# A change to a kernel

A Trainium2 kernel in Tile. Each change is traced through the code before it is run; then its result is given, and at the end why.

## The inputs

From the reference program:

~~~python
D_MODEL = 1024
BATCH = 1
SEQ = 256
DEPTH = 2
N_MIXERS = 2
N_META = 16
D_FF = 2816
CONV_WIDTH = 3
HEAD_DIM = 64
V_DIM = 2 * HEAD_DIM
N_HEADS = D_MODEL // (2 * HEAD_DIM)
ROT_DIM = HEAD_DIM // 4
ROPE_THETA = 500000.0
Q_BLOCK = 128
FRONT_PAD = Q_BLOCK - N_META
N_CONV_LAYERS = (DEPTH + N_MIXERS - 1) // N_MIXERS
N_ATTN_LAYERS = DEPTH // N_MIXERS
NORM_EPS = 1e-6
SUBLN_EPS = 1e-5
NEG_INF = -1e30
DEPTH_2 = 1
HEAD_DIM_2 = 128
DSA_HEADS = 4
MOBA_HEADS = 4
IDX_HEADS = 8
IDX_DIM = 64
DSA_TOPK_MAX = 256
MOBA_BLOCK = 256
MOBA_TOPK = 3
D_FF_2 = -(-8 * D_MODEL // 768) * 256
ROPE_THETA_2 = 10000.0
EPS = 1e-6
NEG = -1e30
DSA_Q_BLOCK = 128
MOBA_Q_BLOCK = 32
DSA_W = DSA_HEADS * HEAD_DIM_2
MOBA_W = MOBA_HEADS * HEAD_DIM_2
IN_SIZES = (DSA_W, DSA_W, DSA_W, IDX_HEADS * IDX_DIM, IDX_DIM, IDX_HEADS,
            MOBA_W, MOBA_W, MOBA_W, D_MODEL, D_MODEL)
IN_W = sum(IN_SIZES)
N_MOD = 6
_drawn_inputs = setup_inputs
def setup_inputs(seed=0):
    out = dict(first_inputs(seed))
    for name, value in second_inputs(seed + 1).items():
        if name != "x":
            out[name + "_2"] = value
    return out
def setup_inputs(seed=0):
    import zlib
    import numpy as np
    out = dict(_drawn_inputs(seed))
    spreads = {}
    factors = {'attn_subln_g': 4.648,
     'ln_ffn2': 3.121,
     'b_mod_2': 3.16,
     'g_mix_norm_2': 8.0,
     'g_ffn_norm_2': 6.875,
     'g_q_dsa_2': 8.0,
     'g_k_dsa_2': 8.0,
     'g_q_moba_2': 8.0,
     'g_k_moba_2': 8.0}
    for name, (base, spread) in spreads.items():
        noise = np.random.default_rng([zlib.crc32(name.encode()), seed]).standard_normal(out[name].shape)
        drawn = base * np.exp(spread * noise) if base else spread * noise
        out[name] = __import__('jax').numpy.asarray(drawn.astype(out[name].dtype))
    for name, factor in factors.items():
        out[name] = (out[name] * factor).astype(out[name].dtype)
    return out
~~~

## The kernel

This version passes the check below. Parts that the changes do not touch are left out, as marked.

~~~python
import math
from contextlib import ExitStack
import numpy as np
import concourse.bass as bass
import concourse.tile as tile
from concourse import mybir
from concourse._compat import with_exitstack
F32 = mybir.dt.float32
F32R = mybir.dt.float32r
BF = mybir.dt.bfloat16
AF = mybir.ActivationFunctionType
ALU = mybir.AluOpType
AX = mybir.AxisListType
D = 1024
DT = D // 128
SEQ = 256
META = 16
TOK = SEQ + META
# ... lines 19 to 21 left out
EPS = 1e-6
# ... lines 23 to 39 left out
def a_order(kind):
    ncols, kts, first = A_STAGES[kind]
# ... lines 42 to 51 left out
def a_depth(kind, c):
    kts = A_STAGES[kind][1]
    return kts[c % len(kts)]
A_STAGES = {
    "gu": (2 * FT, (DT,), 4),
    "down": (DT, (FT,), 1),
    "conv_in": (3 * DT, (DT,), 4),
    "conv_out": (DT, (DT,), 2),
# ... lines 60 to 72 stand in the diff
    if kind == "b2":
        return B_UNITS + 1
    return len(a_order(kind)) // 16
STD_UNITS = sum(stage_units(k) for k, _ in SEQUENCE) - 1
@with_exitstack
def block_kernel(ctx, tc, a, out):
    nc = tc.nc
    V, S, G, P = nc.vector, nc.scalar, nc.gpsimd, nc.tensor
    const = ctx.enter_context(tc.tile_pool(name="const", bufs=1))
    wp = ctx.enter_context(tc.tile_pool(name="wp", bufs=LOOK + 1))
    big = ctx.enter_context(tc.tile_pool(name="big", bufs=1))
    sc = ctx.enter_context(tc.tile_pool(name="sc", bufs=2))
    sm = ctx.enter_context(tc.tile_pool(name="sm", bufs=4))
    pp = ctx.enter_context(tc.tile_pool(name="pp", bufs=8, space=bass.MemoryType.PSUM))
    ctx.enter_context(tc.manual_schedule())
    def bank(name="bank"):
        return pp.tile([128, 512], F32, tag="ps", name=name)
    cols = const.tile([128, NCOLS], F32, name="cols")
    ident = const.tile([128, 128], F32, name="ident")
    identb = const.tile([128, 128], BF, name="identb")
    ones = const.tile([128, 1], F32, name="ones")
    half = const.tile([128, 4], F32, name="half")
    tri = const.tile([128, 128], F32, name="tri")
    trib = const.tile([128, 128], BF, name="trib")
    h = const.tile([128, DT, TOK], F32, name="h")
    warm = const.tile([128, 256], F32R, name="warm")
# ... lines 99 to 104 stand in the diff
    nc.sync.dma_start(cols, a["cols"])
    loads = []
    stage_base = []
    u = 0
    std = 0
    nmod = 0
# ... lines 111 to 117 stand in the diff
                std += 1
            u += 1
            if kind == "down" and i in (0, 1, 2, 4, 5, 6) and nmod < 24:
                loads.append(("m", nmod, nmod))
                nmod += 1
    raws = {}
    st = {"dma": 0, "use": 0, "part": 0, "slot": 0, "lo": None}
    whi, wlo = {}, {}
    macc = {}
    csil = const.tile([128, DT], F32, name="csil")
    def push_dma(to=None):
        while st["dma"] < len(loads) and st["dma"] < st["use"] + RAW:
            i = st["dma"]
            kind, _, src = loads[i]
            r = wp.tile([128, 2048], F32, tag="raw", name="raw", bufs=RAW)
# ... lines 133 to 146 left out
    def later(d, fn):
        seq[0] += 1
        pending.append((st["slot"] + d, seq[0], fn))
    def mod_finish(j):
        acc = macc.pop(j)
        def go():
            p = bank("pmod")
            for i in range(2):
                P.transpose(p[:, i * 128:(i + 1) * 128], acc[:, 0, i * 128:(i + 1) * 128], ident)
            for i in range(2):
                S.activation(p[:, i * 128:(i + 1) * 128], p[:, i * 128:(i + 1) * 128], AF.Copy,
                             accum_out=modT[:, 2 * j + i:2 * j + i + 1])
            G.tensor_tensor(modT[:, 2 * j:2 * j + 2], modT[:, 2 * j:2 * j + 2], col("bmod", 2 * j, 2), op=ALU.add)
# ... lines 160 to 170 left out
    def split_part(limit):
# ... lines 172 to 174 left out
        kind, uu, _ = loads[st["use"]]
# ... lines 176 to 179 left out
        if kind == "m":
            if part == 0:
                macc[uu] = sc.tile([128, 2, 256], F32, tag="macc", name="macc")
# ... lines 183 to 196 left out
        if part == 0:
            whi[uu] = wp.tile([128, 2048], F32R, tag="whi", name="whi")
            wlo[uu] = wp.tile([128, 2048], F32R, tag="wlo", name="wlo")
        s = slice(part * n // np_, (part + 1) * n // np_)
        hi, lo = whi[uu], wlo[uu]
# ... lines 202 to 204 left out
        def go():
            V.tensor_tensor(lo[:, s], r[:, s], hi[:, s], op=ALU.subtract)
            if last:
                advance()
# ... lines 209 to 215 left out
    def slot(quiet=False):
        st["slot"] += 1
        g = st["slot"]
        due = sorted(p for p in pending if p[0] <= g)
        for p in due:
            pending.remove(p)
            p[2]()
        if quiet or g % 4:
            return
        uu, off = divmod(g, 16)
        nxt = loads[st["use"]] if st["use"] < len(loads) else None
        if off in (4, 12):
            if not (nxt and nxt[0] == "m"):
                split_part(uu + LOOK)
        elif nxt and (nxt[0] == "m" or nxt[1] < uu + LOOK):
            split_part(uu + LOOK)
    def flush():
        while pending:
            pending.sort()
            pending.pop(0)[2]()
    def ready(uu):
        while st["use"] < len(loads) and (loads[st["use"]][0] == "m" or loads[st["use"]][1] <= uu):
            if loads[st["use"]][0] == "m" and uu in whi:
                break
            split_part(uu)
    def mm3(p, wh, wl, xh, xl, first, last):
        P.matmul(p, lhsT=wh, rhs=xh, start=first, stop=False)
        P.matmul(p, lhsT=wh, rhs=xl, start=False, stop=False)
        P.matmul(p, lhsT=wl, rhs=xh, start=False, stop=last)
    def stage_a(si, xh, xl, n_of, done, tail=None):
        kind, _ = SEQUENCE[si]
        order = a_order(kind)
        base = stage_base[si]
        ps = {}
        late = []
        for i, (c, k) in enumerate(order):
            kt = a_depth(kind, c)
            uu, j = base + i // 16, i % 16
# ... lines 254 to 276 left out
    OFFS = {TOK: ((0, 0, 16), (16, 16, 128), (144, 144, 128)), SEQ: ((0, 0, 128), (128, 128, 128))}
    def keep_warm(n):
        p = bank("pwarm")
        for _ in range(n):
            P.matmul(p[:, 0:256], lhsT=warm[:, 0:128], rhs=warm, start=True, stop=True)
    def col_sums(p, t, T, first, last):
        for j, (o, _, _) in enumerate(OFFS[T]):
            P.matmul(p[:, j:j + 1], lhsT=t[:, o:o + 128], rhs=ones, start=first and j == 0,
                     stop=last and j == len(OFFS[T]) - 1, skip_group_check=True)
    def stat_fin(p, T, scale, eps):
        n = len(OFFS[T])
        v = sm.tile([128, 4], F32, tag="stv", name="stv")
        V.tensor_scalar(v[:, :n], p[:, :n], scale, eps, op0=ALU.mult, op1=ALU.add)
        r = sm.tile([128, 4], F32, tag="str", name="str")
        G.tensor_tensor(r[:, :n], v[:, :n], half[:, :n], op=ALU.pow)
        return r
    def stat_cols(parts, T, scale, eps):
        p = bank("pst")
        for i, t in enumerate(parts):
            col_sums(p, t, T, i == 0, i == len(parts) - 1)
        return stat_fin(p, T, scale, eps)
    def stat_bcast(r, T):
        p = bank("pbc")
        for j, (_, d, _) in enumerate(OFFS[T]):
            P.transpose(p[:, d:d + 128], r[:, j:j + 1].to_broadcast([128, 128]), ident)
        return p
    def split_xk(xh, xl, hv, k, gname):
        S.activation(xh[:, k], hv[:, k], AF.Copy, scale=col(gname, k))
        V.scalar_tensor_tensor(xl[:, k], hv[:, k], col(gname, k), xh[:, k], op0=ALU.mult, op1=ALU.subtract)
    def square_into(acc, hv, k, T, eng):
        if k == 0:
            S.activation(acc[:, :T], hv[:, 0], AF.Square)
        else:
            q = sc.tile([128, TOK], F32, tag="sq", name="sq", bufs=3)
            S.activation(q[:, :T], hv[:, k], AF.Square)
# ... lines 312 to 317 stand in the diff
        X = {}
        def done(c, p):
            if c == 0:
                S.activation(acc[:, :T], p[:, :T], AF.Square)
            else:
                q = sc.tile([128, TOK], F32, tag="sq", name="sq", bufs=3)
                S.activation(q[:, :T], p[:, :T], AF.Square)
                if c == DT - 1:
                    X["q"] = q
                    V.tensor_scalar(fg[:, c], p[:, :T], pcol(c), None, op0=ALU.mult)
                    return
                later(2, lambda: V.tensor_tensor(acc[:, :T], acc[:, :T], q[:, :T], op=ALU.add))
            S.activation(fg[:, c], p[:, :T], AF.Copy, scale=pcol(c))
# ... lines 331 to 337 stand in the diff
            keep_warm(9)
            r = stat_fin(X["p"], T, 1.0 / D, EPS)
            pb = stat_bcast(r, T)
            keep_warm(12)
# ... lines 342 to 394 stand in the diff
            S.activation(b[:, :T], p[:, :T], AF.Copy)
            R["b"] = b
            if need_r2:
# ... lines 398 to 404 stand in the diff
        return lambda c, k, xh, xl: (xh[:, k], xl[:, k], T)
    def split_out(dh, dl, z, scale=None):
        if scale is None:
            S.activation(dh, z, AF.Copy)
            V.tensor_tensor(dl, z, dh, op=ALU.subtract)
# ... lines 410 to 421 stand in the diff
            if c % 2 == 0:
                keep[m] = p
                return
# ... lines 425 to 445 stand in the diff
    G.memset(ones, 1.0)
    wz = sc.tile([128, 256], F32, tag="gs", name="wz")
    G.memset(wz, 0.0)
    V.tensor_copy(warm, wz)
    S.activation(csil, col("c", 0, DT), AF.Silu)
    nc.gpsimd.dma_start(ident, a["ident"])
    nc.gpsimd.dma_start(tri, a["tri"])
    xh = big.tile([128, DT, TOK], F32R, tag="xh", name="xh")
    xl = big.tile([128, DT, TOK], F32R, tag="xl", name="xl")
    for k in range(DT):
        split_xk(xh, xl, h, k, "f100")
# ... lines 457 to 459 left out
    for k in range(DT):
        square_into(a0, h, k, TOK, G)
        if k % 2:
            split_part(1)
    R = deferred(a0, TOK)
    G.tensor_copy(identb, ident)
    G.tensor_copy(trib, tri)
    for l in range(2):
        for i, p_ in enumerate(("f1", "mx", "f2")):
            G.tensor_scalar(post[:, l, i], col(f"{p_}{l}1", 0, DT), 1.0 if p_ == "mx" else 0.5, None, op0=ALU.mult)
    def pcol(l, i):
# ... lines 471 to 477 stand in the diff
    zh, zl = z2[:, 0], z2[:, 1]
    keep = {}
    def conv_done(c, p):
        m = c // 3
# ... lines 482 to 485 left out
        t = sc.tile([128, TOK], F32, tag="gs", name="cv")
        uu_ = sc.tile([128, TOK], F32, tag="us", name="uu")
        y = sc.tile([128, TOK], F32, tag="sg", name="yy")
        b = sc.tile([128, TOK], F32, tag="pn", name="bb", bufs=3)
        V.tensor_tensor(t, pc_[:, :TOK], R["b2"], op=ALU.mult)
        V.tensor_tensor(uu_, px_[:, :TOK], t, op=ALU.mult)
        S.activation(y, uu_, AF.Copy, scale=col("cw2", m))
        V.tensor_tensor(b, pb_[:, :TOK], R["b"], op=ALU.mult)
        later(2, lambda: conv2(m, y, uu_, b))
    def conv2(m, y, uu_, b):
        V.scalar_tensor_tensor(y[:, 1:], uu_[:, :TOK - 1], col("cw1", m), y[:, 1:], op0=ALU.mult, op1=ALU.add)
        V.scalar_tensor_tensor(y[:, 2:], uu_[:, :TOK - 2], col("cw0", m), y[:, 2:], op0=ALU.mult, op1=ALU.add)
        V.tensor_tensor(y, b, y, op=ALU.mult)
        S.activation(zh[:, m], y, AF.Copy)
        later(2, lambda: V.tensor_tensor(zl[:, m], y, zh[:, m], op=ALU.subtract))
    stage_a(2, xh, xl, plain(TOK), conv_done)
# ... lines 502 to 514 stand in the diff
    tabs = mx.tile([128, 6, TOK], F32, name="tabs")
    rot, rr = tabs[:, 0:2], tabs[:, 2:6]
    nc.gpsimd.dma_start(rot, a["rot"])
# ... lines 518 to 522 left out
    def attn_consts():
        t = at2.tile([128, 64], F32, tag="l64", name="l64")
        l2 = sm.tile([128, 4], F32, tag="l2", name="l2")
# ... lines 526 to 530 left out
        V.tensor_tensor(l2[:, 0:1], l2[:, 3:4], l2[:, 2:3], op=ALU.subtract)
        V.tensor_scalar(lamc, l2[:, 0:1], -LAMBDA_INIT, None, op0=ALU.add)
        V.tensor_scalar(subg, col("sub"), 1.0 - LAMBDA_INIT, None, op0=ALU.mult)
# ... lines 534 to 538 left out
    def head(hd):
        X = {}
# ... lines 541 to 554 left out
            vr = sc.tile([128, TOK], F32, tag="gs", name="vr")
# ... lines 556 to 571 left out
        def s_sc(c):
# ... lines 573 to 575 left out
            if c == 0:
                X["mx"] = sm.tile([128, 4], F32, tag="mx", name="mx")
                X["sum"] = sm.tile([128, 4], F32, tag="sum", name="sum")
                X["e"] = at2.tile([128, 2, 144 + 272], F32, tag="ee", name="ee")
# ... lines 580 to 607 left out
        def s_pv():
# ... lines 609 to 615 left out
            q = sc.tile([128, TOK], F32, tag="sq", name="sq", bufs=3)
# ... lines 617 to 624 left out
            for j in range(2):
                S.activation(o[:, j * 128:(j + 1) * 128], p[:, j * 128:(j + 1) * 128], AF.Copy,
                             scale=r[:, j:j + 1])
# ... lines 628 to 633 left out
        def got(i, p):
            later(1, lambda: (s_q, s_k, s_v)[i](p))
            if i == 2:
                when = (6, 10, 12, 20, 32, 39, 47) if hd < HEADS - 1 else (5, 7, 9, 15, 23, 29, 37)
                for d, f in zip(when, (s_vt, lambda: s_sc(0), lambda: s_sc(1), s_a, s_at, s_pv, s_ot)):
                    later(d, f)
        return got
    heads = {}
    def qkv_done(c, p):
        hd, i = divmod(c, 3)
# ... lines 644 to 646 left out
    def qkv_n(c, k, xh_, xl_):
        if c % 3 == 0:
            return xh_[:, k, META:], xl_[:, k, META:], SEQ
        return xh_[:, k], xl_[:, k], TOK
    stage_a(8, xh, xl, qkv_n, qkv_done)
    hx = h[:, :, META:]
# ... lines 653 to 692 stand in the diff
    at2 = sp.enter_context(tc.tile_pool(name="b2s", bufs=2))
    pre = mx.tile([128, 10, 128], F32, tag="bra", name="pre")
    rot2 = pre[:, 0:4].rearrange("p (f c) d -> p f c d", f=2)
    grow = pre[:, 4:8]
    roti = pre[:, 8:10].rearrange("p f (c d) -> p f c d", c=2)
    kiT = mx.tile([128, SEQ], F32, name="kiT")
    wi = mx.tile([128, 2, 8], F32, name="wi")
# ... lines 700 to 714 stand in the diff
    oh, ol = o2[:, 0], o2[:, 1]
    def idx_rope(dst, src, nh, c):
        n = nh * 64
        ck = roti[:, 0, c][:, None, :].to_broadcast([128, nh, 64])
        t = sc.tile([128, 256], F32, tag="gs", name="it")
# ... lines 720 to 722 left out
        t2 = sc.tile([128, 256], F32, tag="us", name="it2")
        d4 = t2[:, :n].rearrange("p (h f d) -> p h f d", f=2, d=32)
        for f in range(2):
            sk = roti[:, 1, c, 32 * f:32 * f + 32][:, None, :].to_broadcast([128, nh, 32])
            V.tensor_tensor(d4[:, :, f], s4[:, :, 1 - f], sk, op=ALU.mult)
        V.tensor_tensor(dst, t[:, :n], t2[:, :n], op=ALU.add)
    def qi_done(uq, c, p):
        t = at2.tile([128, 256], F32, tag="os", name="qr")
        idx_rope(t, p[:, 0:256], 4, c)
        def tr():
            q = bank("pqi")
            for j in range(2):
                P.transpose(q[:, j * 128:(j + 1) * 128], t[:, j * 128:(j + 1) * 128], ident)
            S.activation(qiT[:, 2 * uq:2 * uq + 2, c * 128:(c + 1) * 128],
                         q[:, 0:256].rearrange("p (j t) -> p j t", j=2), AF.Copy)
# ... lines 738 to 751 stand in the diff
        V.tensor_scalar(wi[:, c], p[:, 64:72], IDX_SCALE, None, op0=ALU.mult)
        G.tensor_copy(t[:, 1], t[:, 0])
        def tr():
            q = bank("pki")
            P.transpose(q[:, 0:128], t.rearrange("p a d -> p (a d)"), ident)
            S.activation(kiT[:, c * 128:(c + 1) * 128], q[:, 0:128], AF.Copy)
        later(6, tr)
        later(12 + 6 * c, lambda: idx_scores(c))
    accs = {}
    def idx_scores(c):
        n = 128 * (c + 1)
        acc = sc.tile([128, TOK], F32, tag=("rb", "rb2")[c], name="iacc", bufs=1)
        accs[c] = acc
        def pair(j):
            for b in range(2):
                p = bank("pix")
                P.matmul(p[:, 0:n], lhsT=qiT[64 * b:64 * b + 64, j, c * 128:(c + 1) * 128],
                         rhs=kiT[64 * b:64 * b + 64, 0:n], start=True, stop=True)
                r = sc.tile([128, TOK], F32, tag="sq", name="ir", bufs=3)
                S.activation(r[:, :n], p[:, :n], AF.Relu)
                w = wi[:, c, 2 * j + b:2 * j + b + 1]
                if j == 0 and b == 0:
                    V.tensor_scalar(acc[:, :n], r[:, :n], w, None, op0=ALU.mult)
                else:
                    V.scalar_tensor_tensor(acc[:, :n], r[:, :n], w, acc[:, :n], op0=ALU.mult, op1=ALU.add)
        for j in range(4):
            later(1 + 3 * j + c, lambda j=j: pair(j))
        later(14 + 3 * c, lambda: topk(c))
    def topk(c):
        n = 128 * (c + 1)
        acc = accs.pop(c)
# ... lines 783 to 794 left out
            t = sc.tile([128, TOK], F32, tag="sq", name="tm", bufs=3)
# ... lines 796 to 802 left out
    def qk_done(gi, dst, c, p):
        q = sc.tile([128, TOK], F32, tag="sq", name="sq", bufs=3)
# ... lines 805 to 811 left out
        def ro():
            t = sc.tile([128, 256], F32, tag="gs", name="qn")
# ... lines 814 to 816 left out
            t2 = sc.tile([128, 256], F32, tag="us", name="qt2")
# ... lines 818 to 826 left out
            def tr():
# ... lines 828 to 834 left out
    def b_head(hd, q, k, v, dsa):
        X = {}
# ... lines 837 to 853 left out
        def s_n():
            e = X["e"]
            r = sm.tile([128, 2], F32, tag="rcp", name="rc2")
            V.reciprocal(r, X["su"])
            for c, s in ((0, slice(0, 128)), (1, slice(128, 384))):
                V.tensor_scalar(e[:, s], e[:, s], r[:, c:c + 1], None, op0=ALU.mult)
        def s_t():
            p = bank("pbt")
            for j in range(3):
                P.transpose(p[:, j * 128:(j + 1) * 128], X["e"][:, j * 128:(j + 1) * 128], ident)
            t = at2.tile([128, 384], F32, tag="ee", name="et2")
            S.activation(t, p[:, 0:384], AF.Copy)
            X["t"] = t
        def s_pv():
            p = bank("pbo")
            P.matmul(p[:, 0:256], lhsT=v[:, 0], rhs=X["t"][:, 0:256], start=True, stop=False)
            P.matmul(p[:, 128:256], lhsT=v[:, 1], rhs=X["t"][:, 256:384], start=False, stop=True)
            split_out(oh[:, hd], ol[:, hd], p[:, 0:256])
        return s_sc, s_n, s_t, s_pv
# ... lines 873 to 886 stand in the diff
                key = (n[0], bu)
                if c == 0:
                    XT[key] = at2.tile([128, 2, SEQ], F32, tag=n[0] + "T", name=n[0] + "T")
                qk_done(2 * br + (n[0] == "k"), XT[key], c, p)
            else:
                if c == 0:
                    XT["v", bu] = at2.tile([128, 2, 2, 128], F32, tag="vT", name="vT")
                v = XT["v", bu]
                S.activation(v[:, :, c], p[:, 0:256].rearrange("p (h d) -> p h d", h=2), AF.Copy)
                if c == 1:
                    k_, q_ = XT["k", bu - 2], XT["q", bu - 1]
                    hp = (bu - 3) // 3
                    for i in range(2):
                        wait = 10 if br else 14
                        steps = b_head(2 * hp + i, q_[:, i], k_[:, i], v[:, i], br == 0)
# ... lines 902 to 1001 stand in the diff
    return w.reshape(k // 128, 128, n // 128, 128)
def _pack(kind, cols):
    t = np.stack([cols[c][k] for c, k in a_order(kind)])
    return np.ascontiguousarray(t.reshape(-1, 16, 128, 128).transpose(0, 2, 1, 3)).reshape(-1, 128, 2048)
def _col_list(w):
    t = _tiles(w)
    return [t[:, :, c, :] for c in range(t.shape[2])]
def _interleave(*ws):
    ls = [_col_list(w) for w in ws]
    return [l[i] for i in range(len(ls[0])) for l in ls]
# ... lines 1012 to 1017 left out
def _arrays(i):
    A = {}
    h = np.concatenate([i["meta_tokens"], i["x"][0]], axis=0)
# ... lines 1021 to 1038 left out
    co, si = _rope(TOK, 16, 500000.0)
# ... lines 1040 to 1047 left out
    def table(dim):
        c_, s_ = _rope(SEQ, dim, 10000.0)
# ... lines 1050 to 1057 left out
    seg = [w2[:, off[j]:off[j + 1]] for j in range(11)]
    A["wk"] = _b_unit(np.concatenate([seg[4], seg[5]], axis=1))
    def gu(w):
        return _pack("gu", _interleave(w[:, :DFF], w[:, DFF:]))
    def ffn(w1, w2_):
        return [gu(w1), _pack("down", _col_list(w2_))]
    cin = i["conv_w_in"][0]
    qkv = i["attn_w_qkv"][0]
    qi = seg[3].reshape(2, 4, 128, 2, 256).transpose(0, 2, 1, 3, 4).reshape(2, 128, 2048)
    bu = [qi]
    for q, k, v in ((0, 1, 2), (6, 7, 8)):
        for j in range(2):
            for s in (k, q, v):
                bu.append(_b_unit(seg[s][:, 256 * j:256 * (j + 1)])[None])
    W = []
    W += ffn(i["ffn1_w_gu"][0], i["ffn1_w_down"][0])
    W += [_pack("conv_in", _interleave(cin[:, :D], cin[:, D:2 * D], cin[:, 2 * D:]))]
    W += [_pack("conv_out", _col_list(i["conv_w_out"][0]))]
    W += ffn(i["ffn2_w_gu"][0], i["ffn2_w_down"][0])
    W += ffn(i["ffn1_w_gu"][1], i["ffn1_w_down"][1])
# ... lines 1078 to 1086 stand in the diff
    assert A["w"].shape[0] == STD_UNITS
    wm = i["w_mod_2"][0]
    A["wmod"] = np.ascontiguousarray(wm.reshape(DT, 128, 24, 256).transpose(2, 1, 0, 3)).reshape(24, 128, 2048)
    return A
def kernel(**inputs):
# ... lines 1092 to 1095 left out
    aps = {n[3:]: nc.dram_tensor(n, v.shape, mybir.dt.from_np(v.dtype), kind="ExternalInput").ap()
           for n, v in arrays.items()}
    out = nc.dram_tensor("out_dram", (DT, 128, SEQ), F32, kind="ExternalOutput").ap()
# ... lines 1099 to 1102 left out
    return np.ascontiguousarray(got.reshape(D, SEQ).T).reshape(1, SEQ, D)
~~~

## The check

Each version is built for the chip and then run in the instruction-level simulator with its race detector on. The run must end, and the outputs must be finite and agree with the reference within bounds. A version can fail by a data race, a semaphore race, a deadlock, NaN or inf, wrong values, a read of memory that it has not written, or a refusal by the build. The simulator fills memory that was never written with NaN and refuses most reads of bytes that still belong to an earlier tile. Tile gives a tile its slot at its first write; tiles of one tag take their slots in the order in which the code first writes them, while other ready work may be reordered; a deadlock over slots is found when the kernel is built.

## Change 1, to the kernel above

~~~diff
--- before.py
+++ after.py
@@ -60,13 +60,14 @@
     "qkv": (3 * DT, (DT,), 4),
     "o": (DT, (DT,), 6),
     "bra": (DT, (4,), 1),
-    "merge": (3 * DT, (DT, DT, 4), 1),
+    "gpre": (4, (DT,), 4),
+    "merge": (2 + 3 * (DT - 2), (4, 4) + (DT, DT, 4) * (DT - 2), 1),
     "out2": (DT, (DT,), 2),
 }
 SEQUENCE = [
     ("gu", "f1_0"), ("down", "f1_0"), ("conv_in", "cin"), ("conv_out", "cout"), ("gu", "f2_0"), ("down", "f2_0"),
     ("gu", "f1_1"), ("down", "f1_1"), ("qkv", "qkv"), ("o", "o"), ("gu", "f2_1"), ("down", "f2_1"),
-    ("b2", "in2"), ("bra", "bra"), ("merge", "merge"), ("out2", "out2"), ("gu", "ff_2"), ("down", "ff_2"),
+    ("gpre", "gpre"), ("b2", "in2"), ("bra", "bra"), ("merge", "merge"), ("out2", "out2"), ("gu", "ff_2"), ("down", "ff_2"),
 ]
 B_UNITS = 14
 def stage_units(kind):
@@ -99,6 +100,8 @@
     modT = const.tile([128, 48], F32, name="modT")
     lamc = const.tile([128, 1], F32, name="lamc")
     post = const.tile([128, 2, 3, DT], F32, name="post")
+    def gain(name):
+        return lambda k: col(name, k)
     def col(name, j=0, n=1):
         o = COLS[name][0]
         return cols[:, o + j:o + j + n]
@@ -111,7 +114,7 @@
     for kind, _ in SEQUENCE:
         stage_base.append(u)
         for i in range(stage_units(kind)):
-            if kind == "b2" and i == 2:
+            if kind == "b2" and i == 0:
                 loads.append(("k", u, 0))
             else:
                 loads.append(("w", u, std))
@@ -312,6 +315,15 @@
             eng.tensor_tensor(acc[:, :T], acc[:, :T], q[:, :T], op=ALU.add)
     def new_acc():
         return sc.tile([128, TOK], F32, tag="acc", name="acc")
+    def new_x(T, shift=None):
+        n = T + (2 if shift is not None else 0)
+        xh = big.tile([128, DT, n], F32R, tag="xh", name="xh")
+        xl = big.tile([128, DT, n], F32R, tag="xl", name="xl")
+        if shift is not None:
+            sb = shift[:, :, None].to_broadcast([128, DT, 2])
+            S.activation(xh[:, :, T:n], sb, AF.Copy)
+            V.tensor_tensor(xl[:, :, T:n], sb, xh[:, :, T:n], op=ALU.subtract)
+        return xh, xl
     def postnorm_evac(T, pcol):
         fg = big.tile([128, DT, T], F32, tag="fg", name="fg")
         acc = new_acc()
@@ -331,7 +343,7 @@
         def tail():
             X["p"] = bank("pst")
             col_sums(X["p"], acc, T, True, False)
-        def finish(hv, gname, need_r2=False):
+        def finish(hv, gcol, need_r2=False, shift=None):
             flush()
             keep_warm(4)
             col_sums(X["p"], X["q"], T, False, True)
@@ -342,53 +354,40 @@
             rs = sc.tile([128, TOK], F32, tag="rs", name="rs", bufs=1)
             V.tensor_tensor(fg[:, 0], fg[:, 0], pb[:, :T], op=ALU.mult)
             S.activation(rs[:, :T], pb[:, :T], AF.Copy)
-            xh = big.tile([128, DT, T], F32R, tag="xh", name="xh") if gname else None
-            xl = big.tile([128, DT, T], F32R, tag="xl", name="xl") if gname else None
+            xh, xl = new_x(T, shift)
             nd = 3
             for k in range(nd, DT):
                 G.tensor_tensor(fg[:, k], fg[:, k], rs[:, :T], op=ALU.mult)
             a2 = new_acc()
-            def hi(k):
-                if gname:
-                    S.activation(xh[:, k], hv[:, k], AF.Copy, scale=col(gname, k))
             def lo(k):
-                if gname:
-                    V.scalar_tensor_tensor(xl[:, k], hv[:, k], col(gname, k), xh[:, k], op0=ALU.mult,
-                                           op1=ALU.subtract)
-            def square(k):
-                if gname:
-                    square_into(a2, hv, k, T, G)
-                else:
-                    if k < 5:
-                        square_into(a2, hv, k, T, V)
-                        return
-                    if k == 5:
-                        col_sums(X["p2"], a2, T, True, False)
-                    q = sc.tile([128, TOK], F32, tag="sq", name="sq", bufs=3)
-                    S.activation(q[:, :T], hv[:, k], AF.Square)
-                    col_sums(X["p2"], q, T, False, k == DT - 1)
-            if not gname:
-                X["p2"] = bank("pst")
+                V.scalar_tensor_tensor(xl[:, k, :T], hv[:, k], gcol(k), xh[:, k, :T], op0=ALU.mult, op1=ALU.subtract)
             for k in range(DT):
                 if 0 < k < nd:
                     V.tensor_tensor(fg[:, k], fg[:, k], rs[:, :T], op=ALU.mult)
                 V.tensor_tensor(hv[:, k], hv[:, k], fg[:, k], op=ALU.add)
-                hi(k)
+                S.activation(xh[:, k, :T], hv[:, k], AF.Copy, scale=gcol(k))
                 if k >= 1:
                     lo(k - 1)
                     if k >= 2:
-                        square(k - 2)
+                        square_into(a2, hv, k - 2, T, G)
             lo(DT - 1)
-            square(DT - 2)
-            square(DT - 1)
-            if not gname:
-                return X["p2"]
+            square_into(a2, hv, DT - 2, T, G)
+            square_into(a2, hv, DT - 1, T, G)
             return xh, xl, deferred(a2, T, need_r2)
         return done, tail, finish
     def deferred(acc, T, need_r2=False):
         R = {}
         def go():
-            R["col"] = stat_cols([acc], T, 1.0 / D, EPS)
+            p = bank("pst")
+            n = len(OFFS[T])
+            v = sm.tile([128, 4], F32, tag="stv", name="stv")
+            for j, (o, _, _) in enumerate(OFFS[T]):
+                P.transpose(p[:, j * 128:(j + 1) * 128], acc[:, o:o + 128], ident)
+            V.tensor_reduce(v[:, :n], p[:, :n * 128].rearrange("p (j f) -> p j f", j=n), axis=AX.X, op=ALU.add)
+            G.tensor_scalar(v[:, :n], v[:, :n], 1.0 / D, EPS, op0=ALU.mult, op1=ALU.add)
+            r = sm.tile([128, 4], F32, tag="str", name="str")
+            G.tensor_tensor(r[:, :n], v[:, :n], half[:, :n], op=ALU.pow)
+            R["col"] = r
         def go2():
             p = stat_bcast(R["col"], T)
             b = sc.tile([128, TOK], F32, tag="rb", name="rb", bufs=1)
@@ -398,7 +397,7 @@
                 b2 = sc.tile([128, TOK], F32, tag="rb2", name="rb2", bufs=1)
                 V.tensor_tensor(b2[:, :T], b[:, :T], b[:, :T], op=ALU.mult)
                 R["b2"] = b2
-        later(24, go)
+        later(23, go)
         later(29, go2)
         return R
     def plain(T):
@@ -410,12 +409,12 @@
         else:
             S.activation(dh, z, AF.Copy, scale=scale)
             V.scalar_tensor_tensor(dl, z, scale, dh, op0=ALU.mult, op1=ALU.subtract)
-    def ffn(si, xh, xl, T, R, done2, tail2=None):
+    def ffn(si, xh, xl, T, R, done2, tail2=None, shift=False):
         with tc.tile_pool(name="ffn", bufs=1) as fp:
             ah = fp.tile([128, FT, TOK], F32R, name="ah")
             al = fp.tile([128, FT, TOK], F32R, name="al")
-            ffn_body(si, xh, xl, T, R, done2, tail2, ah, al)
-    def ffn_body(si, xh, xl, T, R, done2, tail2, ah, al):
+            ffn_body(si, xh, xl, T, R, done2, tail2, shift, ah, al)
+    def ffn_body(si, xh, xl, T, R, done2, tail2, shift, ah, al):
         keep = {}
         def done(c, p):
             m = c // 2
@@ -425,21 +424,27 @@
             pg, pu = keep.pop(m), p
             s = sc.tile([128, TOK], F32, tag="sg", name="sg")
             u_ = sc.tile([128, TOK], F32, tag="us", name="us")
-            if R is not None:
-                g_ = sc.tile([128, TOK], F32, tag="gs", name="gs")
-                V.tensor_tensor(g_[:, :T], pg[:, :T], R["b"][:, :T], op=ALU.mult)
+            g_ = sc.tile([128, TOK], F32, tag="gs", name="gs")
+            V.tensor_tensor(g_[:, :T], pg[:, :T], R["b"][:, :T], op=ALU.mult)
+            if shift:
+                b = sm.tile([128, 2], F32, tag="bias", name="bias")
+                V.tensor_copy(b[:, 0:1], pg[:, T:T + 1])
+                V.tensor_copy(b[:, 1:2], pu[:, T:T + 1])
+                S.activation(s[:, :T], g_[:, :T], AF.Silu, bias=b[:, 0:1])
+            else:
                 S.activation(s[:, :T], g_[:, :T], AF.Silu)
-                V.tensor_tensor(u_[:, :T], pu[:, :T], R["b"][:, :T], op=ALU.mult)
-            else:
-                S.activation(s[:, :T], pg[:, :T], AF.Silu)
+            V.tensor_tensor(u_[:, :T], pu[:, :T], R["b"][:, :T], op=ALU.mult)
             def e1():
-                V.tensor_tensor(u_[:, :T], s[:, :T], u_[:, :T] if R is not None else pu[:, :T], op=ALU.mult)
+                if shift:
+                    V.scalar_tensor_tensor(u_[:, :T], u_[:, :T], b[:, 1:2], s[:, :T], op0=ALU.add, op1=ALU.mult)
+                else:
+                    V.tensor_tensor(u_[:, :T], s[:, :T], u_[:, :T], op=ALU.mult)
                 S.activation(ah[:, m, :T], u_[:, :T], AF.Copy)
             def e2():
                 V.tensor_tensor(al[:, m, :T], u_[:, :T], ah[:, m, :T], op=ALU.subtract)
             later(2, e1)
             later(5, e2)
-        stage_a(si, xh, xl, plain(T), done)
+        stage_a(si, xh, xl, plain(T + (2 if shift else 0)), done)
         stage_a(si + 1, ah, al, lambda c, k, xh_, xl_: (xh_[:, k, :T], xl_[:, k, :T], T), done2, tail2)
     push_dma()
     G.memset(half, -0.5)
@@ -471,7 +476,7 @@
         return lambda c: post[:, l, i, c:c + 1]
     done, tail, finish = postnorm_evac(TOK, pcol(0, 0))
     ffn(0, xh, xl, TOK, R, done, tail)
-    xh, xl, R = finish(h, "mx00", need_r2=True)
+    xh, xl, R = finish(h, gain("mx00"), need_r2=True)
     mp = ctx.enter_context(ExitStack())
     mx = mp.enter_context(tc.tile_pool(name="conv", bufs=1))
     z2 = mx.tile([128, 2, DT, TOK], F32R, name="z2")
@@ -502,13 +507,13 @@
     done, tail, finish = postnorm_evac(TOK, pcol(0, 1))
     stage_a(3, zh, zl, plain(TOK), done, tail)
     mp.close()
-    xh, xl, R = finish(h, "f200")
+    xh, xl, R = finish(h, gain("f200"))
     done, tail, finish = postnorm_evac(TOK, pcol(0, 2))
     ffn(4, xh, xl, TOK, R, done, tail)
-    xh, xl, R = finish(h, "f110")
+    xh, xl, R = finish(h, gain("f110"))
     done, tail, finish = postnorm_evac(TOK, pcol(1, 0))
     ffn(6, xh, xl, TOK, R, done, tail)
-    xh, xl, R = finish(h, "mx10")
+    xh, xl, R = finish(h, gain("mx10"))
     mp = ctx.enter_context(ExitStack())
     mx = mp.enter_context(tc.tile_pool(name="attn", bufs=1))
     at2 = mp.enter_context(tc.tile_pool(name="attn2", bufs=2))
@@ -653,40 +658,38 @@
     done, tail, finish = postnorm_evac(SEQ, pcol(1, 1))
     stage_a(9, zh, zl, plain(SEQ), done, tail)
     mp.close()
-    xh, xl, R = finish(hx, "f210")
+    xh, xl, R = finish(hx, gain("f210"))
     done, tail, finish = postnorm_evac(SEQ, pcol(1, 2))
     ffn(10, xh, xl, SEQ, R, done, tail)
-    pst2 = finish(hx, None)
     def mod(i, k=0, n=1):
         return modT[:, 8 * i + k:8 * i + k + n]
     gsc = const.tile([128, 2, DT], F32, name="gsc")
     for i, (m, g) in enumerate(((1, "gm"), (4, "gf"))):
         V.scalar_tensor_tensor(gsc[:, i], mod(m, 0, DT), 1.0, col(g, 0, DT), op0=ALU.add, op1=ALU.mult)
-    def modnorm(i, pst):
-        keep_warm(9)
-        r = stat_fin(pst, SEQ, 1.0 / D, EPS)
-        pb = stat_bcast(r, SEQ)
-        keep_warm(12)
-        rs = sc.tile([128, TOK], F32, tag="rs", name="rs", bufs=1)
-        xh = big.tile([128, DT, SEQ], F32R, tag="xh", name="xh")
-        xl = big.tile([128, DT, SEQ], F32R, tag="xl", name="xl")
+    xh, xl, R = finish(hx, lambda k: gsc[:, 0, k:k + 1], shift=mod(0, 0, DT))
+    ga = [sc.tile([128, 2, SEQ], F32, tag="macc", name="ga") for _ in range(2)]
+    def gate_pre(c, p):
+        def go():
+            b = sm.tile([128, 2], F32, tag="bias", name="bias")
+            V.tensor_scalar(b[:, 0:1], p[:, SEQ:SEQ + 1], 0.5, None, op0=ALU.mult)
+            t = ga[c // 2][:, c % 2]
+            V.tensor_tensor(t, p[:, :SEQ], R["b"][:, :SEQ], op=ALU.mult)
+            S.activation(t, t, AF.Tanh, bias=b[:, 0:1], scale=0.5)
+        later(1, go)
+    stage_a(12, xh, xl, plain(SEQ + 2), gate_pre)
+    def normed():
         t = big.tile([128, DT, SEQ], F32, tag="fg", name="xn")
-        V.tensor_tensor(t[:, 0], hx[:, 0], pb[:, :SEQ], op=ALU.mult)
-        S.activation(rs[:, :SEQ], pb[:, :SEQ], AF.Copy)
-        for k in range(3, DT):
-            G.tensor_tensor(t[:, k], hx[:, k], rs[:, :SEQ], op=ALU.mult)
         def lo(k):
-            V.tensor_tensor(xl[:, k], t[:, k], xh[:, k], op=ALU.subtract)
+            V.tensor_tensor(xl[:, k, :SEQ], t[:, k], xh[:, k, :SEQ], op=ALU.subtract)
         for k in range(DT):
-            if 0 < k < 3:
-                V.tensor_tensor(t[:, k], hx[:, k], rs[:, :SEQ], op=ALU.mult)
-            V.tensor_scalar(t[:, k], t[:, k], gsc[:, i, k:k + 1], mod(3 * i, k), op0=ALU.mult, op1=ALU.add)
-            S.activation(xh[:, k], t[:, k], AF.Copy)
+            eng = V if k < 4 else G
+            eng.tensor_tensor(t[:, k], hx[:, k], R["b"][:, :SEQ], op=ALU.mult)
+        for k in range(DT):
+            V.tensor_scalar(t[:, k], t[:, k], gsc[:, 0, k:k + 1], mod(0, k), op0=ALU.mult, op1=ALU.add)
+            S.activation(xh[:, k, :SEQ], t[:, k], AF.Copy)
             if k:
                 lo(k - 1)
         lo(DT - 1)
-        return xh, xl
-    xh, xl = modnorm(0, pst2)
     mp = ctx.enter_context(ExitStack())
     mx = mp.enter_context(tc.tile_pool(name="b2", bufs=1))
     sp = ctx.enter_context(ExitStack())
@@ -700,15 +703,6 @@
     nc.gpsimd.dma_start(rot2, a["rot2"])
     nc.gpsimd.dma_start(roti, a["roti"])
     nc.gpsimd.dma_start(grow, a["grow"])
-    rg = big.tile([128, 4, 2, 2, 128], F32, tag="fg", name="rg")
-    for i in range(4):
-        if i in (0, 2):
-            G.tensor_scalar(grow[:, i], grow[:, i], 128 ** -0.5, None, op0=ALU.mult)
-        G.tensor_tensor(rg[:, i, 0], rot2[:, 0], grow[:, i][:, None, :].to_broadcast([128, 2, 128]), op=ALU.mult)
-        for hf in range(2):
-            o = slice(64 * hf, 64 * hf + 64)
-            G.tensor_tensor(rg[:, i, 1, :, o], rot2[:, 1, :, o],
-                            grow[:, i, 64 * (1 - hf):64 * (2 - hf)][:, None, :].to_broadcast([128, 2, 64]), op=ALU.mult)
     qiT = mx.tile([128, 4, SEQ], F32, name="qiT")
     msk = mx.tile([128, 2, 256], BF, name="msk")
     o2 = mx.tile([128, 2, 8, SEQ], F32R, name="o2")
@@ -738,14 +732,17 @@
         later(9, tr)
     def ki_done(p):
         r = sc.tile([128, TOK], F32, tag="gs", name="kw")
-        S.activation(r[:72, :SEQ], p[:72, :SEQ], AF.Copy)
+        b = sm.tile([128, 2], F32, tag="bias", name="bias")
+        V.tensor_copy(b[:72, 0:1], p[:72, SEQ:SEQ + 1])
+        V.tensor_tensor(r[:72, :SEQ], p[:72, :SEQ], R["b"][:72, :SEQ], op=ALU.mult)
+        V.tensor_scalar(r[:72, :SEQ], r[:72, :SEQ], b[:72, 0:1], None, op0=ALU.add)
         def tr():
             q = bank("pkw")
             for c in range(2):
                 P.transpose(q[:, c * 128:c * 128 + 72], r[:72, c * 128:(c + 1) * 128], ident[:72, :72])
             for c in range(2):
                 ki_rope(c, q[:, c * 128:c * 128 + 72])
-        later(3, tr)
+        later(5, tr)
     def ki_rope(c, p):
         t = sc.tile([128, 2, 64], F32, tag="pn", name="kr", bufs=3)
         idx_rope(t[:, 0], p[:, 0:64], 1, c)
@@ -873,14 +870,14 @@
     def run_head(d, steps):
         for off, f in zip((0, 6, 11, 16), steps):
             later(d + off, f)
-    base = stage_base[12]
-    BU = ["qi", "qi", "ki"] + [n + str(i) for b in "ab" for i in range(2) for n in ("k", "q", "v")]
+    base = stage_base[13]
+    BU = ["ki", "qi", "qi"] + [n + str(i) for b in "ab" for i in range(2) for n in ("k", "q", "v")]
     assert len(BU) == B_UNITS + 1
     XT = {}
     def b_done(bu, c, p):
         n = BU[bu]
         if n == "qi":
-            qi_done(bu, c, p)
+            qi_done(bu - 1, c, p)
         else:
             br = 0 if bu < 9 else 1
             if n[0] in "kq":
@@ -902,100 +899,121 @@
                         run_head(wait + 6 * i, steps)
     for bu in range(B_UNITS + 1):
         uu = base + bu
+        if bu == 2:
+            continue
+        ready(uu)
+        if bu == 0:
+            p = bank("pki")
+            n = SEQ + 2
+            for k in range(DT):
+                mm3(p[:72, :n], whi[uu][:, 72 * k:72 * k + 72], wlo[uu][:, 72 * k:72 * k + 72], xh[:, k], xl[:, k],
+                    k == 0, k == DT - 1)
+                if k == DT - 1:
+                    ki_done(p)
+                slot()
+                slot()
+            normed()
+            rg = big.tile([128, 4, 2, 2, 128], F32, tag="fg", name="rg")
+            for i in range(4):
+                if i in (0, 2):
+                    G.tensor_scalar(grow[:, i], grow[:, i], 128 ** -0.5, None, op0=ALU.mult)
+                G.tensor_tensor(rg[:, i, 0], rot2[:, 0], grow[:, i][:, None, :].to_broadcast([128, 2, 128]), op=ALU.mult)
+                for hf in range(2):
+                    o = slice(64 * hf, 64 * hf + 64)
+                    G.tensor_tensor(rg[:, i, 1, :, o], rot2[:, 1, :, o],
+                                    grow[:, i, 64 * (1 - hf):64 * (2 - hf)][:, None, :].to_broadcast([128, 2, 64]), op=ALU.mult)
+            continue
         if bu == 1:
-            continue
-        if bu == 0:
             ps = {(b, c): bank("bcol") for b in range(2) for c in range(2)}
             for k in range(DT):
                 if k % 4 == 0:
                     ready(uu + k // 4)
                 wu = uu + k // 4
+                for half_ in range(2):
+                    for b in range(2):
+                        s = slice(((k % 4) * 2 + b) * 256, ((k % 4) * 2 + b + 1) * 256)
+                        for c in range(2):
+                            t = slice(c * 128, (c + 1) * 128)
+                            p = ps[b, c][:, 0:256]
+                            if half_ == 0:
+                                P.matmul(p, lhsT=xh[:, k, t], rhs=whi[wu][:, s], start=k == 0, stop=False)
+                                P.matmul(p, lhsT=xh[:, k, t], rhs=wlo[wu][:, s], start=False, stop=False)
+                            else:
+                                P.matmul(p, lhsT=xl[:, k, t], rhs=whi[wu][:, s], start=False, stop=k == DT - 1)
                 for b in range(2):
-                    s = slice(((k % 4) * 2 + b) * 256, ((k % 4) * 2 + b + 1) * 256)
                     for c in range(2):
-                        t = slice(c * 128, (c + 1) * 128)
-                        p = ps[b, c][:, 0:256]
-                        P.matmul(p, lhsT=xh[:, k, t], rhs=whi[wu][:, s], start=k == 0, stop=False)
-                        P.matmul(p, lhsT=xh[:, k, t], rhs=wlo[wu][:, s], start=False, stop=False)
-                        P.matmul(p, lhsT=xl[:, k, t], rhs=whi[wu][:, s], start=False, stop=k == DT - 1)
                         if k == DT - 1:
-                            b_done(b, c, ps[b, c])
+                            b_done(1 + b, c, ps[b, c])
                         slot()
             continue
-        ready(uu)
-        if bu == 2:
-            p = bank("pki")
-            for k in range(DT):
-                mm3(p[:72, :SEQ], whi[uu][:, 72 * k:72 * k + 72], wlo[uu][:, 72 * k:72 * k + 72], xh[:, k], xl[:, k],
-                    k == 0, k == DT - 1)
-                if k == DT - 1:
-                    ki_done(p)
-                slot()
-                slot()
-            continue
-        w = 256
         for c in range(2):
             t = slice(c * 128, (c + 1) * 128)
             p = bank("bcol")
             for k in range(DT):
-                s = slice(k * w, (k + 1) * w)
-                P.matmul(p[:, :w], lhsT=xh[:, k, t], rhs=whi[uu][:, s], start=k == 0, stop=False)
-                P.matmul(p[:, :w], lhsT=xh[:, k, t], rhs=wlo[uu][:, s], start=False, stop=False)
-                P.matmul(p[:, :w], lhsT=xl[:, k, t], rhs=whi[uu][:, s], start=False, stop=k == DT - 1)
+                s = slice(k * 256, (k + 1) * 256)
+                P.matmul(p[:, :256], lhsT=xh[:, k, t], rhs=whi[uu][:, s], start=k == 0, stop=False)
+                P.matmul(p[:, :256], lhsT=xh[:, k, t], rhs=wlo[uu][:, s], start=False, stop=False)
+                P.matmul(p[:, :256], lhsT=xl[:, k, t], rhs=whi[uu][:, s], start=False, stop=k == DT - 1)
                 if k == DT - 1:
                     b_done(bu, c, p)
                 slot()
     bra = mx.tile([128, DT, SEQ], F32, tag="bra", name="bra")
     def bra_done(c, p):
         S.activation(bra[:, c], p[:, :SEQ], AF.Copy)
-    stage_a(13, oh, ol, plain(SEQ), bra_done)
+    stage_a(14, oh, ol, plain(SEQ), bra_done)
     flush()
     sp.close()
     mg = mp.enter_context(tc.tile_pool(name="merge", bufs=1))
     mh = mg.tile([128, DT, SEQ], F32R, name="mh")
     ml = mg.tile([128, DT, SEQ], F32R, name="ml")
     keep3 = {}
+    def merge_col(c):
+        return (c, 2) if c < 2 else (2 + (c - 2) // 3, (c - 2) % 3)
     def merge_done(c, p):
-        j, i = divmod(c, 3)
+        j, i = merge_col(c)
+        if c < 2:
+            keep3[0], keep3[1] = ga[j][:, 0], ga[j][:, 1]
+            V.scalar_tensor_tensor(keep3[0], keep3[0], 1.0, bra[:, j], op0=ALU.add, op1=ALU.mult)
         if i < 2:
-            t = sc.tile([128, TOK], F32, tag=("gs", "us")[i], name="bt")
-            S.activation(t[:, :SEQ], p[:, :SEQ], AF.Tanh, scale=0.5)
+            t = sc.tile([128, TOK], F32, tag=("gs", "us")[i], name="bt")[:, :SEQ]
+            S.activation(t, p[:, :SEQ], AF.Tanh, scale=0.5)
             keep3[i] = t
             if i == 0:
-                V.scalar_tensor_tensor(t[:, :SEQ], t[:, :SEQ], 1.0, bra[:, j], op0=ALU.add, op1=ALU.mult)
+                V.scalar_tensor_tensor(t, t, 1.0, bra[:, j], op0=ALU.add, op1=ALU.mult)
             return
         t0, t1 = keep3.pop(0), keep3.pop(1)
-        V.scalar_tensor_tensor(t1[:, :SEQ], t1[:, :SEQ], 1.0, p[:, :SEQ], op0=ALU.add, op1=ALU.mult)
-        V.tensor_tensor(t1[:, :SEQ], t1[:, :SEQ], t0[:, :SEQ], op=ALU.add)
-        split_out(mh[:, j], ml[:, j], t1[:, :SEQ], scale=0.5)
+        V.scalar_tensor_tensor(t1, t1, 1.0, p[:, :SEQ], op0=ALU.add, op1=ALU.mult)
+        V.tensor_tensor(t1, t1, t0, op=ALU.add)
+        split_out(mh[:, j], ml[:, j], t1, scale=0.5)
     def merge_n(c, k, xh_, xl_):
-        if c % 3 == 2:
+        if merge_col(c)[1] == 2:
             return oh[:, 4 + k], ol[:, 4 + k], SEQ
-        return xh_[:, k], xl_[:, k], SEQ
-    stage_a(14, xh, xl, merge_n, merge_done)
+        return xh_[:, k, :SEQ], xl_[:, k, :SEQ], SEQ
+    stage_a(15, xh, xl, merge_n, merge_done)
     acc2 = new_acc()
-    Y = {}
+    xh, xl = new_x(SEQ, mod(3, 0, DT))
     def out2_done(c, p):
         V.scalar_tensor_tensor(hx[:, c], p[:, :SEQ], mod(2, c), hx[:, c], op0=ALU.mult, op1=ALU.add)
+        def e1():
+            S.activation(xh[:, c, :SEQ], hx[:, c], AF.Copy, scale=gsc[:, 1, c:c + 1])
+            square_into(acc2, hx, c, SEQ, G)
+        def e2():
+            V.scalar_tensor_tensor(xl[:, c, :SEQ], hx[:, c], gsc[:, 1, c:c + 1], xh[:, c, :SEQ], op0=ALU.mult,
+                                   op1=ALU.subtract)
         if c < DT - 1:
-            later(1, lambda: square_into(acc2, hx, c, SEQ, G))
+            later(1, e1)
+            later(3, e2)
         else:
-            Y["q"] = sc.tile([128, TOK], F32, tag="sq", name="sq", bufs=3)
-            S.activation(Y["q"][:, :SEQ], hx[:, c], AF.Square)
-    def out2_tail():
-        Y["p"] = bank("pst")
-        col_sums(Y["p"], acc2, SEQ, True, False)
-    stage_a(15, mh, ml, plain(SEQ), out2_done, out2_tail)
+            e1()
+            e2()
+    stage_a(16, mh, ml, plain(SEQ), out2_done)
     mp.close()
-    flush()
-    keep_warm(4)
-    col_sums(Y["p"], Y["q"], SEQ, False, True)
-    xh, xl = modnorm(1, Y["p"])
+    R = deferred(acc2, SEQ)
     def fin(c, p):
         o = sc.tile([128, TOK], F32, tag="pn", name="fo", bufs=3)
         V.scalar_tensor_tensor(o[:, :SEQ], p[:, :SEQ], mod(5, c), hx[:, c], op0=ALU.mult, op1=ALU.add)
         nc.sync.dma_start(out[c], o[:, :SEQ])
-    ffn(16, xh, xl, SEQ, None, fin)
+    ffn(17, xh, xl, SEQ, R, fin, shift=True)
     flush()
 def _tiles(w):
     k, n = w.shape
@@ -1078,9 +1096,11 @@
     W += [_pack("qkv", _interleave(qkv[:, :D], qkv[:, D:2 * D], qkv[:, 2 * D:]))]
     W += [_pack("o", _col_list(i["attn_w_o"][0]))]
     W += ffn(i["ffn2_w_gu"][1], i["ffn2_w_down"][1])
+    ga, gb, wb = seg[9], seg[10], i["w_br_moba_2"][0]
+    W += [_pack("gpre", _interleave(ga[:, :256], gb[:, :256]))]
     W += bu
     W += [_pack("bra", _col_list(i["w_br_dsa_2"][0]))]
-    W += [_pack("merge", _interleave(seg[9], seg[10], i["w_br_moba_2"][0]))]
+    W += [_pack("merge", _col_list(wb[:, :256]) + _interleave(ga[:, 256:], gb[:, 256:], wb[:, 256:]))]
     W += [_pack("out2", _col_list(i["w_out_2"][0]))]
     W += ffn(i["w_gate_up_2"][0], i["w_down_2"][0])
     A["w"] = np.concatenate(W, axis=0)
~~~

### Trace

1. The hunks, in order.
 - Stage tables: new "gpre" stage (4 columns, depth 8); "merge" becomes 20 columns; SEQUENCE indices shift by one from b2 on.
 - `gain(name)` is added. The "k" load moves from b2 unit 2 to unit 0.
 - `new_x`: `xh`/`xl` of tag xh/xl, T+2 wide when a shift is given.
 - `finish`: takes a gain function and a shift; the no-gain branch goes.
 - `deferred.go`: transposes plus a reduce replace `stat_cols`; slot 24 becomes 23.
 - `ffn`: shift bias through a new sm tag "bias".
 - `modnorm` goes; `ga` (sc tag macc), `gate_pre` and `normed` (big tag fg) come. `rg` moves into the b2 loop.
 - `ki_done`: scales by `R["b"]`, adds a bias; `later(3, tr)` becomes `later(5, tr)`.
 - b2 loop: order becomes ki, qi, qi, then the rest.
 - merge, out2 and the final ffn are rewired; host packing follows.

2. Unit counts. gpre has 4*8 = 32 tiles, 2 units. merge has 2*4 + 6*(8+8+4) = 128 tiles, 8 units. The old merge had 8*20 = 160 tiles, 10 units, so the total is unchanged. Host packing gives 4 columns for gpre and 2 + 3*6 = 20 for merge, depths 4,4,8,8,4 and so on. BU has 1+2+12 = 15 names, equal to `B_UNITS + 1`. The "k" load at i == 0 leaves the standard loads qi0, qi1, then the 12 others, which is the order of `bu`. These agree.

3. `gsc` is now computed before `finish`, whose `flush()` used to run first. Could `modT` columns 8..15 or 32..39 still be pending? `mod_finish(j)` writes columns 2j and 2j+1, so column 39 needs j = 19. Each down stage queues six, so j = 19 follows unit 1 of the down stage of f2_1, which has 8*22/16 = 11 units. Some nine units (about 144 slots) remain before `finish`. The exact delay is on left-out lines; the printed distances show no problem. The shift `mod(0)` comes from j = 0..3, far earlier.

4. `deferred.go`: for TOK, three transposes fill p[:, 0:384] of one 512-column bank. `V.tensor_reduce` has a single PSUM input. The GpSimd instructions touch only `v`, `half` and `r`, all in SBUF, which respects the rule in the Trainium skill's PSUM page that GpSimd cannot reach PSUM. The reduction over the 128 feature lanes equals the old ones-matmul.

5. `gate_pre`: with the four columns interleaved, column 0 would end at i = 28, and its `go` be due at slot 29 after `go2`, which is also due at 29 with a smaller sequence number. The order lines are left out, but the same `go2` at 29 already serves ffn column 1. tanh(0.5*p*rb + 0.5*bias) matches the gate argument, with `b` holding half the shift product. Columns ga0, gb0, ga1, gb1 land in `ga[0][:,0]`, `ga[0][:,1]`, `ga[1][:,0]`, `ga[1][:,1]`, as `merge_done` reads them. Tag macc has two slots and all 24 "m" loads precede, four down stages of six each.

6. `normed` overwrites `xh[:, k, :SEQ]` after the ki matmuls in code order, so those write-after-read orders are Tile's to make. Its tile of tag fg is followed by `rg` of the same tag, first written after the last `lo`. `R["b"]` (tag rb) has its last reads in `ki_done` and `normed`, before `idx_scores` gives the tag to `iacc`. That closes.

7. The b2 order. Does everything that depends on both ki and qi still come after both? Take s0 as the value of `st["slot"]` when `ki_done(p)` is called at k = 7 of bu 0. Two `slot()` calls follow, so bu 1 begins at s0+2.
 - `later(5, tr)`: `tr` runs in slot s0+5 and calls `ki_rope(0)` and `ki_rope(1)`.
 - In `ki_rope`, `later(6, tr)` writes `kiT` at s0+11.
 - `later(12 + 6 * c, lambda: idx_scores(c))` runs at s0+17 for c = 0 and s0+23 for c = 1. The hunk offsets (-3 after the `ki_done` hunk, -3 at the `run_head` hunk) show no change between, so this line stands.
 - `later(1 + 3 * j + c, ...)`: for c = 0 the pairs run at s0+18, 21, 24, 27; for c = 1 at s0+25, 28, 31, 34.
 
 The first instruction of `pair(0)` reads `lhsT=qiT[64 * b:64 * b + 64, j, c * 128:(c + 1) * 128]`, that is `qiT[0:64, 0, 0:128]`.

8. Who writes `qiT`, and when? Only `S.activation(qiT[:, 2 * uq:2 * uq + 2, ...` in `qi_done`'s `tr`, queued by `later(9, tr)`. The bu 1 loop makes one `slot()` per (b, c) for each k: 4 per k, 32 in all. First trip k = 0 spans s0+3..s0+6; middle trip k = 3 reaches s0+18; last trip k = 7 starts at s0+30.
 - `b_done(1, 0, ...)` is called with the counter at s0+30, so uq 0, c 0 is written at s0+39.
 - The other three come at s0+40, 41, 42.

 So `pair(0)` for c = 0 is emitted in the slot of k = 3 of the qi loop, 21 slots before the first write of any byte of `qiT`. All eight pairs of both c end by s0+34.

9. Might another line fill `qiT` or hold the pairs back? `qiT = mx.tile([128, 4, SEQ], F32, name="qiT")` is a bare allocation in a pool opened just before; no memset or DMA to it is printed. The pending list fires by slot number alone and has no link to `qi_done`. In the kernel before the change the qi writes came first: bu 0 began 46 slots before `ki_done`, and their writes fell at slots 37..40 from its start, so the 12-slot delay was enough. Moving ki ahead removed that distance, and raising 3 to 5 restores only two slots. Tile orders accesses by the order in which the code issues them, so a read issued first does not wait for a later write. The read therefore meets a tile without its first write.

10. The remaining places. `out2_done`: e1 and e2 read `xh` rebound just before the stage and not rebound after, and for c = 7 they are called at once, so `acc2` is complete before `go` at slot 23. The final ffn reads 258 columns and `bias` columns T from PSUM, with `V.scalar_tensor_tensor` on SBUF operands. In host packing `ga`, `gb`, `wb` are set before use. No fault shows there.

11. Weighing: the `qiT` read in step 7 lies in straight code order and is certain on every schedule. Its direct form is a matmul operand that nothing has written. If it were allowed through, NaN would follow in the scores; a build refusal over a tile with no slot is a lesser possibility. The forecast is a read of unwritten memory.

Verdict before the run: it reads memory that it has not written, or goes out of bounds (chance of passing: 3 in 100).

### Result

The version read memory that it had not written, or went out of bounds.

~~~text
RuntimeError: Attempt to read data for sbuf tensor qiT_12757 (id: 1208) accessed memory that's potentially conflicting with
  - z3_8478 (line 526, id: 765)
  - ah_10243 (line 414, id: 987)
~~~

## Trying a fix

Steps 7 to 9 found this: the message's qiT_12757 is the tile pair(0) reads before its first write, and z3_8478 (line 526) and ah_10243 (line 414) are earlier tiles under its bytes. idx_scores needs a start past s0+42, leaving ki first.

~~~diff
--- before.py
+++ after.py
@@ -754,5 +754,5 @@
             S.activation(kiT[:, c * 128:(c + 1) * 128], q[:, 0:128], AF.Copy)
         later(6, tr)
-        later(12 + 6 * c, lambda: idx_scores(c))
+        later(42 + 6 * c, lambda: idx_scores(c))
     accs = {}
     def idx_scores(c):
~~~

idx_scores now runs at s0+47 and s0+53, its first pair at s0+48, past the last qiT write at s0+42. Those starts are 13 and 19 slots after bu 3 begins, as before the change; topk comes at s0+61 and s0+70, the first head at s0+95. Tags sq and rb2 therefore meet the same neighbours. The risk is a second fault hidden in the merge, the gates or the final shift. Chance of passing: 82 in 100.

The patched version passed the check.

The run confirms that starting the scores 30 slots later cures the fault; it does not show that 42 is the least delay, and the patched version was not run on a chip. "needs a start past s0+42" is false: `idx_scores(0)` may start at s0+39, since `pair(0)` follows at s0+40 and the uq 1 halves are read from s0+46. No valid overlap with the qi loop is given up: the four qi sums close only at k = 7 of the qi loop, so no score can be computed before that. The trigger still sits in `ki_rope`, tied to qi by count alone.

## Why change 1 failed

Two rules meet here. The checker refuses most reads of a tile whose bytes still belong to an earlier tile, this matmul operand's among them, and Tile does not make a read wait for a write that the code issues later.

What protected these lines before was the unit order: counted from the start of the old bu 0, `qiT` was written at 37 to 40, and `pair(0)` came at 62.

A chip would be harmed too, by the code's order: the scores come from leftover bytes. How far the mask changes rests on left-out lines of `topk`.

The trace in hindsight. Steps 7 and 8 decided it, and their slot numbers hold, as do the old 46 and 37..40 in step 9.

Step 11 is false in "NaN would follow in the scores": NaN fill is for memory never written, while the message names earlier tiles that may hold these bytes, so leftover values are the likely content. The result also settles its doubt about a build refusal: the error is an attempted read.

Step 3 rested on left-out lines for the delay of `mod_finish`, step 5 for `a_order`. The patched version keeps both pieces and passes. The trace named no second fault, and the run showed none.

To carry over. When a change reorders producers in a kernel whose work is queued by slot delays, recompute the slot of each consumer's read against the slot in which the bytes it reads are written, for every producer, above all where the consumer is triggered by only one of its two producers.
